# A change to a kernel

A Trainium2 kernel in raw Bass for eight cores. Each change is traced through the code before it is run; then its result is given, and at the end why.

## The inputs

From the reference program:

~~~python
D_MODEL = 1024
BATCH = 1
SEQ = 1024
DEPTH = 1
DEC_BATCH = 1
DEC_SEQ = 64
PAST_LEN = 1024
CHUNK = 64
HEAD_DIM = 64
N_HEADS = (D_MODEL // 2) // HEAD_DIM
ATT_DIM = N_HEADS * HEAD_DIM
CONV_DIM = D_MODEL // 2
CONV_W = 3
MIX_DIM = ATT_DIM + CONV_DIM
IN_DIM = 4 * ATT_DIM + N_HEADS + 4 * CONV_DIM
SPLIT_POINTS = (ATT_DIM, 2 * ATT_DIM, 3 * ATT_DIM, 4 * ATT_DIM, 4 * ATT_DIM + N_HEADS,
                4 * ATT_DIM + N_HEADS + CONV_DIM, 4 * ATT_DIM + N_HEADS + 2 * CONV_DIM,
                4 * ATT_DIM + N_HEADS + 3 * CONV_DIM)
Q_BLOCK = 128
ATTN_SCALE = HEAD_DIM ** -0.5
EPS = 1e-6
NEG = -1e30
kernel_name = "fox_shortconv_parallel_hybrid_step"
_drawn_inputs = setup_inputs
def setup_inputs(seed: int = 0) -> dict:
    key = jax.random.key(seed)
    ks = jax.random.split(key, 16)
    f32 = jnp.float32
    x_prompt = jax.random.normal(ks[0], (BATCH, SEQ, D_MODEL), f32)
    x_sample = jax.random.normal(ks[1], (DEC_BATCH, DEC_SEQ, D_MODEL), f32)
    cache_k = jax.random.normal(ks[2], (DEPTH, DEC_BATCH, PAST_LEN, N_HEADS, HEAD_DIM), f32)
    cache_v = jax.random.normal(ks[3], (DEPTH, DEC_BATCH, PAST_LEN, N_HEADS, HEAD_DIM), f32)
    cache_logf = jax.nn.log_sigmoid(3.0 + jax.random.normal(ks[4], (DEPTH, DEC_BATCH, PAST_LEN, N_HEADS), f32))
    state_conv = 0.5 * jax.random.normal(ks[5], (DEPTH, DEC_BATCH, CONV_W - 1, CONV_DIM), f32)
    norm_g = 1.0 + 0.01 * jax.random.normal(ks[6], (DEPTH, D_MODEL), f32)
    w_in = jax.random.normal(ks[7], (DEPTH, D_MODEL, IN_DIM), f32) * D_MODEL ** -0.5
    b_f = jax.random.uniform(ks[8], (DEPTH, N_HEADS), f32, minval=1.0, maxval=6.0)
    q_norm_g = 1.0 + 0.01 * jax.random.normal(ks[9], (DEPTH, HEAD_DIM), f32)
    k_norm_g = 1.0 + 0.01 * jax.random.normal(ks[10], (DEPTH, HEAD_DIM), f32)
    conv_w = jax.random.normal(ks[11], (DEPTH, CONV_W, CONV_DIM), f32) * CONV_W ** -0.5
    att_out_g = 1.0 + 0.01 * jax.random.normal(ks[12], (DEPTH, ATT_DIM), f32)
    conv_out_g = 1.0 + 0.01 * jax.random.normal(ks[13], (DEPTH, CONV_DIM), f32)
    w_out = jax.random.normal(ks[14], (DEPTH, MIX_DIM, D_MODEL), f32) * (0.5 * MIX_DIM ** -0.5)
    return {"x_prompt": x_prompt, "x_sample": x_sample, "cache_k": cache_k, "cache_v": cache_v,
            "cache_logf": cache_logf, "state_conv": state_conv, "norm_g": norm_g, "w_in": w_in,
            "b_f": b_f, "q_norm_g": q_norm_g, "k_norm_g": k_norm_g, "conv_w": conv_w,
            "att_out_g": att_out_g, "conv_out_g": conv_out_g, "w_out": w_out}
def setup_inputs(seed=0):
    import zlib
    import numpy as np
    out = dict(_drawn_inputs(seed))
    spreads = {}
    factors = {'cache_logf': 27.115,
     'state_conv': 9.285,
     'norm_g': 3.817,
     'q_norm_g': 8.0,
     'k_norm_g': 5.107,
     'att_out_g': 64.0,
     'conv_out_g': 64.0}
    for name, (base, spread) in spreads.items():
        noise = np.random.default_rng([zlib.crc32(name.encode()), seed]).standard_normal(out[name].shape)
        drawn = base * np.exp(spread * noise) if base else spread * noise
        out[name] = __import__('jax').numpy.asarray(drawn.astype(out[name].dtype))
    for name, factor in factors.items():
        out[name] = (out[name] * factor).astype(out[name].dtype)
    return out
~~~

## The kernel

This version passes the check below. Parts that the changes do not touch are left out, as marked.

~~~python
from contextlib import ExitStack
import concourse.bass as bass
from concourse import mybir
ALU = mybir.AluOpType
ACT = mybir.ActivationFunctionType
AX = mybir.AxisListType.X
F32 = mybir.dt.float32
F32R = mybir.dt.float32r
BF16 = mybir.dt.bfloat16
NCORES = 8
P = 128
DM = 1024
KD = DM // P
NH = 8
HD = 64
AD = NH * HD
CD = 512
# ... lines 18 to 28 stand in the diff
HALO = 2
OC = HALO + P + HALO + QS
YC = OC - HALO
S0 = P + HALO
KVF = 2 * AD + NH
CHUNKS = [(0, 320), (320, 640), (640, KVF)]
K_A, K_B = 320, 192
V_B = 128
V_C = AD - V_B
NOWN = 24
KINDS = [("q", j) for j in range(CJ)] + [(k, j) for j in range(CJ) for k in "ChB"] + [("g", j) for j in range(CJ)] + [
# ... lines 40 to 42 left out
SMALL = {}
for _name, _n in (("gx", KD), ("gq", 1), ("gk", 1), ("gk_row", HD), ("ga_g", CJ), ("gc_g", CJ), ("tap", CJ * 3), ("past", CJ * 2),
# ... lines 45 to 60 stand in the diff
        LIMIT = 229368
        def region(first, end=LIMIT):
            spot = [first]
            def put(name, shape, dt):
                size = 2 if dt == BF16 else 4
                for n in shape[1:]:
                    size *= n
                t = nc.alloc_sbuf_tensor_at(name, shape, dt, offset=spot[0])
                spot[0] += (size + 31) // 32 * 32
                assert spot[0] <= end, (name, spot[0], end)
                return t
            return put, spot
        put, spot = region(16512)
        squares_f = put("squares_f", [P, 2 * P], F32)
        ident, upto_f = squares_f[:, 0:P], squares_f[:, P:2 * P]
# ... lines 76 to 81 left out
        eps_c = put("eps_c", [P, 1], F32)
        warm = put("warm", [P, 1], F32)
        small_f = put("small_f", [P, NSMALL], F32)
        gx, gq, gk, gk_row, ga_g, gc_g, tap, past, b_bc, vis, bias = (small_f[:, c0:c0 + n] for c0, n in SMALL.values())
# ... lines 86 to 90 left out
        x_ss = put("x_ss", [P, NT], F32)
        x_rms = put("x_rms", [P, NT], F32)
        x_inv = put("x_inv", [P, NT], F32)
        k_eps = put("k_eps", [P, NT], F32)
        k_ss = put("k_ss", [P, NT, NH], F32)
        k_rms = put("k_rms", [P, NT, NH], F32)
        k_inv = put("k_inv", [P, NT, NH], F32)
        lf = put("lf", [P, NB, NH], F32)
        fx = put("fx", [P, NT, NH], F32)
        f1 = put("f1", [P, NT, NH], F32)
        f2 = put("f2", [P, NT, NH], F32)
        f3 = put("f3", [P, NT, NH], F32)
# ... lines 103 to 111 left out
        q_f = scratch[:, 0:CJ * YC].rearrange("p (j n) -> p j n", j=CJ)
        q_sq = scratch[:, CJ * YC:2 * CJ * YC].rearrange("p (j n) -> p j n", j=CJ)
        gates, _ = region(own_at, spot[0])
# ... lines 115 to 122 left out
        conv, _ = region(conv_at, spot[0])
# ... lines 124 to 127 left out
        qp_hi = put("qp_hi", [P, NH, P], F32R)
        qp_lo = put("qp_lo", [P, NH, P], F32R)
        qs = put("qs", [P, CJ, QUAD], F32)
        kt = put("kt", [P, NH, SEQ], F32R)
# ... lines 132 to 140 stand in the diff
        keys_end = spot[0]
        w_raw = put("w_raw", [P, RAW, KVF], F32)
        ring_at = spot[0]
        ring = put("ring", [P, SLOTS - RAW, KD * P], F32)
        early, _ = region(ring_at + KD * P * 4, spot[0])
        xr1 = early("xr1", [P, KD * P], F32)
        xo = early("xo", [P, KD, OC], F32)
        first = spot[0]
        put, spot = region(first)
        w_hi = put("w_hi", [P, KD, KVF], F32R)
        w_lo = put("w_lo", [P, KD, KVF], F32R)
        xh = put("xh", [P, 2, KD * 2 * P], F32R)
        xr0 = put("xr0", [P, KD * P], F32)
        xt = put("xt", [P, DM], F32)
        k_out = k_sq
        put, spot = region(first)
# ... lines 157 to 162 left out
        before = put("before", [P, NB, NH], F32)
        neg_c = put("neg_c", [P, NB, NH], F32)
# ... lines 165 to 171 stand in the diff
        att_t = put("att_t", [P, CJ, YC], F32)
        a_inv = put("a_inv", [P, YC], F32)
        att_g = put("att_g", [P, CJ, YC], F32)
        y_out = put("y_out", [P, NOUT, YC], F32)
        put, _ = region(sums_at, sums_end)
        y_sum = put("y_sum", [P, 3, YC], F32)
        ps = ctx.enter_context(nc.psum_tensor("ps", [P, 8, 512], F32))
        sem = lambda name: ctx.enter_context(nc.semaphore(name))
# ... lines 180 to 182 left out
        x_loaded = [sem("x_loaded_0"), sem("x_loaded_1")]
        xt_loaded = sem("xt_loaded")
# ... lines 185 to 191 left out
        k_stored = sem("k_stored")
        v_stored = sem("v_stored")
# ... lines 194 to 196 left out
        consts_made = sem("consts_made")
        pads_made = sem("pads_made")
# ... lines 199 to 204 left out
        x_low_made = sem("x_low_made")
        x_squared = sem("x_squared")
        x_rooted = sem("x_rooted")
        x_inverted = sem("x_inverted")
# ... lines 209 to 216 stand in the diff
        k_taken = sem("k_taken")
        vf_taken = sem("vf_taken")
# ... lines 219 to 225 stand in the diff
        z_folded = sem("z_folded")
        a_folded = sem("a_folded")
# ... lines 228 to 230 left out
        block_made = sem("block_made")
        block_taken = sem("block_taken")
# ... lines 233 to 236 left out
        q_high_made = sem("q_high_made")
        q_ready = sem("q_ready")
# ... lines 239 to 273 left out
        out_z_put = sem("out_z_put")
        out_a_made = sem("out_a_made")
# ... lines 276 to 295 stand in the diff
            return (b + RAW) % SLOTS
        def block(b):
# ... lines 298 to 310 left out
        def score_bank(i):
            return 0 if i % 2 else 3
# ... lines 313 to 323 stand in the diff
            dve = C_GROUPS[g][3]
            return (c_taken_dve if dve else c_taken_act), sum(C_GROUPS[n][3] == dve for n in range(g + 1))
        program = ctx.enter_context(nc.Block())
        @program.sync
        def _(sp):
            def load_x(p):
# ... lines 330 to 343 stand in the diff
                sp.dma_start(w_raw[:, k % RAW, :], w_kvf[:, k, :]).then_inc(raw_loaded[k % RAW], 16)
            def load_block(b):
                i = slot(b)
                if b >= SLOTS:
                    sp.wait_ge(*block_used(b - SLOTS))
                elif i < RAW:
                    sp.wait_ge(w_low_made, KD)
                elif i == RAW + 1:
                    sp.wait_ge(x_low_made, 2)
                elif i > RAW + 1:
                    sp.wait_ge(own_normed, 1)
                sp.dma_start(block(b), w_blocks[b]).then_inc(block_loaded[i], 16)
# ... lines 356 to 367 left out
            sp.dma_start(masks_f[:, :], masks).then_inc(consts_loaded, 16)
# ... lines 369 to 374 left out
            load_xt(1)
            load_block(1)
# ... lines 377 to 394 stand in the diff
                cols = slice(half * 512, (half + 1) * 512)
                sp.dma_start(ckt[:, :, cols], cached_kt[:, :, cols]).then_inc(cache_k_loaded[half], 16)
            sp.dma_start(cv[:, :, :], cached_v).then_inc(cache_v_loaded, 16)
            sp.wait_ge(k_gained, 2)
            sp.dma_start(k_own, k_out[:, :]).then_inc(k_stored, 16)
            sp.wait_ge(vf_taken, NT)
            sp.dma_start(v_own, v_sb[:, OWN, :]).then_inc(v_stored, 16)
            load_block(NOWN + 3)
            sp.dma_start(y_out[:, :, :], x_own[:, :, HALO:OC]).then_inc(residual_loaded, 16)
# ... lines 404 to 421 left out
        def _(act):
            def x_high(p):
                act.wait_ge(x_loaded[p % 2], 16 * (p // 2 + 1))
                if p >= 2:
                    act.wait_ge(chunk_made, 3 * (p - 1))
                k0 = XK if p < 2 else 0
                act.copy(x_view(p)[:, k0:KD, 0, :], x_raw(p)[:, k0:KD, :]).then_inc(x_high_made, 1)
            def x_first(p):
                act.wait_ge(x_first_loaded[p], 16)
                act.copy(x_view(p)[:, 0:XK, 0, :], x_raw(p)[:, 0:XK, :]).then_inc(x_first_high, 1)
            def w_high(k, c0=0, c1=KVF):
                act.wait_ge(raw_loaded[k % RAW], 16 * (k // RAW + 1))
                act.activation(w_hi[:, k, c0:c1], w_raw[:, k % RAW, c0:c1], ACT.Copy, scale=gx[:, k:k + 1]).then_inc(
# ... lines 435 to 500 stand in the diff
            w_high(0, 0, W_FIRST)
            x_first(0)
# ... lines 503 to 523 left out
            take_vf(0)
            square_a(1)
# ... lines 526 to 556 stand in the diff
                if p == 3:
                    act.wait_ge(block_taken, CJ)
                    act.activation(q_sq, q_f, ACT.Square).then_inc(q_squared, 1)
                if p == 5:
                    act.wait_ge(q_scaled, 1)
                    for odd, (r, other) in enumerate(HALVES):
                        for to in (r, other):
                            ins = act.copy(qp_hi[to, odd:NH:2, :], q_f[r, :, 0:P])
                    ins.then_inc(q_high_made, 1)
# ... lines 566 to 634 left out
            act.activation(a_inv[:, :], ps[:, 6, 0:YC], ACT.Sqrt, scale=1.0 / AD, bias=eps_c[:, :]).then_inc(a_rooted, 1)
        @program.gpsimd
        def _(pool):
# ... lines 638 to 650 stand in the diff
                    pool.wait_ge(own_folded, n)
                pool.tensor_tensor(own_sq[:, 0:half, :], own_sq[:, 0:half, :], own_sq[:, half:2 * half, :], ALU.add).then_inc(own_folded, 1)
            def fold(squares, folded, ready):
                for j in range(1, CJ):
# ... lines 655 to 657 left out
                    pool.tensor_tensor(squares[:, 0, :], squares[:, 0, :], squares[:, j, :], ALU.add).then_inc(folded, 1)
# ... lines 659 to 667 left out
        def _(dve):
            done = [0]
            def link(ins):
                done[0] += 1
                ins.then_inc(dve_chain, 1)
                dve.wait_ge(dve_chain, done[0])
            def x_low(p):
                dve.wait_ge(x_high_made, p + 1)
                v = x_view(p)
                ks = slice(XK if p < 2 else 0, KD)
                dve.tensor_tensor(v[:, ks, 1, :], x_raw(p)[:, ks, :], v[:, ks, 0, :].bitcast(F32), ALU.subtract).then_inc(x_low_made, 1)
            def x_first(p):
                dve.wait_ge(x_first_high, p + 1)
                v = x_view(p)
                dve.tensor_tensor(v[:, 0:XK, 1, :], x_raw(p)[:, 0:XK, :], v[:, 0:XK, 0, :].bitcast(F32), ALU.subtract).then_inc(x_first_low, 1)
            def w_lower(k, c0=0, c1=KVF):
                high, low, n = (w_high_made, w_low_made, k + 1) if c1 == KVF else (w_first_high, w_first_low, 1)
                dve.wait_ge(high, n)
                dve.scalar_tensor_tensor(out=w_lo[:, k, c0:c1], in0=w_raw[:, k % RAW, c0:c1], scalar=gx[:, k:k + 1],
# ... lines 687 to 733 stand in the diff
                got = ps[:, own_bank(b), 0:cols.stop - cols.start]
                dve.wait_ge(block_made, b + 1)
                if kind in "qag":
                    to = {"q": q_f, "a": ga, "g": gc}[kind]
                    dve.tensor_copy(to[:, j, :], got).then_inc(block_taken, 1)
                if kind == "C":
                    dve.tensor_copy(c_sb[:, :], got).then_inc(block_taken, 1)
                    dve.wait_ge(block_taken, b + 1)
                if kind == "h":
                    dve.tensor_tensor(u_sb[:, :], got, c_sb[:, :], ALU.mult).then_inc(block_taken, 1)
                    dve.wait_ge(block_taken, b + 1)
                    s = slice(HALO + P, HALO + P + HALO)
                    link(dve.tensor_tensor(u_sb[:, s], u_sb[:, s], past[:, j, :], ALU.add))
                    dve.tensor_copy(u_last[:, j, 0:2], u_sb[:, P:P + HALO]).then_inc(u_kept, 1)
                    dve.tensor_copy(u_last[:, j, 2:4], u_sb[:, OC - HALO:OC]).then_inc(u_kept, 1)
                    link(dve.tensor_scalar(y_cv[:, :], u_sb[:, 0:YC], tap[:, j, 0:1], None, ALU.mult))
                    for n in (1, 2):
                        link(dve.scalar_tensor_tensor(out=y_cv[:, :], in0=u_sb[:, n:n + YC], scalar=tap[:, j, n:n + 1],
                                                      in1=y_cv[:, :], op0=ALU.mult, op1=ALU.add))
                if kind == "B":
                    dve.tensor_tensor(z[:, j, :], got, y_cv[:, :], ALU.mult).then_inc(block_taken, 1)
                    dve.wait_ge(block_taken, b + 1)
            def own_norm(k0, k1):
                for k in range(k0, k1):
                    ins = dve.scalar_tensor_tensor(out=ho[:, k, :], in0=xo[:, k, :], scalar=gx[:, k:k + 1], in1=r_own[:, :],
                                                   op0=ALU.mult, op1=ALU.mult)
# ... lines 760 to 766 stand in the diff
                for j in range(CJ):
                    for half in range(2):
                        r = slice(half * HD, (half + 1) * HD)
                        ins = dve.tensor_scalar(qs[r, j, half * QS:(half + 1) * QS], q_f[r, j, S0:YC], gq_new[r, :], None, ALU.mult)
                ins.then_inc(q_ready, 1)
                dve.tensor_scalar(q_f[:, :, 0:P], q_f[:, :, 0:P], gq_prompt[:, :], None, ALU.mult).then_inc(q_scaled, 1)
            dve.memset(eps_c[:, :], EPS).then_inc(consts_made, 1)
# ... lines 774 to 799 left out
            dve.tensor_copy(sel_s[:, :], masks_f[:, P + NS:MASKS]).then_inc(consts_made, 1)
            k_sum(0)
            x_low(2)
            k_norm(0)
            k_sum(1)
# ... lines 805 to 849 stand in the diff
            link(dve.reciprocal(f1[:, :, :], f4[:, :, :]))
            link(dve.tensor_scalar(f4[:, :, :], f4[:, :, :], -1.0, None, ALU.add))
# ... lines 852 to 860 stand in the diff
            take_block(23)
# ... lines 862 to 964 left out
            def finish(n):
# ... lines 966 to 970 left out
                else:
                    dve.wait_ge(y_made, n - 2)
                    link(dve.tensor_tensor(y_sum[:, n % 3, :], ps[:, A_BANKS[n], 0:YC], a_inv[:, :], ALU.mult))
                    dve.tensor_tensor(y_out[:, n, :], y_out[:, n, :], y_sum[:, n % 3, :], ALU.add).then_inc(y_last_made, 1)
# ... lines 975 to 977 left out
        def _(pe):
            def product(out, a_hi, a_lo, b_hi_, b_lo_, first, last):
                pe.matmul(out, a_hi, b_hi_, start=first, stop=False)
# ... lines 981 to 1003 stand in the diff
                for k in range(KD):
# ... lines 1005 to 1024 stand in the diff
                cols = own_cols(KINDS[b][0])
                out = ps[:, own_bank(b), 0:cols.stop - cols.start]
# ... lines 1027 to 1030 left out
            def own(b):
                if b == 0:
                    pe.wait_ge(own_normed, 1)
                elif b in (2, 3):
                    pe.wait_ge(k_taken, 4)
                elif b >= 4:
                    pe.wait_ge(block_taken, b - 1)
                own_block(b)
# ... lines 1039 to 1041 left out
            for k in range(KD):
# ... lines 1043 to 1046 left out
                for p in range(2):
# ... lines 1048 to 1051 left out
                    for c in range(3):
# ... lines 1053 to 1055 left out
                        if k == KD - 1:
                            m.then_inc(chunk_made, 1)
                if k == 3:
                    pe.wait_ge(own_folded, 3)
# ... lines 1060 to 1097 stand in the diff
            turn_k(LAST)
            own(23)
            pe.wait_ge(q_ready, 1)
# ... lines 1101 to 1170 left out
            def weigh_sample(part):
# ... lines 1172 to 1174 left out
                for b in range(CJ * part, CJ * part + CJ):
                    for j in range(CJ):
                        rows_j = slice(j * QUAD, (j + 1) * QUAD)
                        pe.matmul(ps[rows_j, 2, 0:P], pt_s[:, b, rows_j], cv[:, b, j * P:(j + 1) * P], start=b == 0, stop=False)
                if part:
# ... lines 1180 to 1186 stand in the diff
                    pe.wait_ge(p_taken_dve, 2 * p + 2)
                    if p >= 2:
# ... lines 1189 to 1191 left out
                c0 = p % 2 * 2 * P
# ... lines 1193 to 1272 left out
def kernel(**inputs):
# ... lines 1274 to 1277 left out
    x, xs, w = a["x_prompt"][0], a["x_sample"][0], a["w_in"][0]
    f0 = 4 * AD
    col = {"q": 0, "a": 3 * AD, "B": f0 + NH, "C": f0 + NH + CD, "h": f0 + NH + 2 * CD, "g": f0 + NH + 3 * CD}
    def by_row_block(m):
        return np.ascontiguousarray(m.reshape(KD, P, -1).transpose(1, 0, 2))
# ... lines 1283 to 1286 left out
    for branch, m in OUT_ITEMS:
        rows = slice(CJ, KD) if branch == "z" else slice(0, CJ)
        blocks.append(np.concatenate([outs[2 * m][:, rows], outs[2 * m + 1][:, rows]], axis=1))
# ... lines 1290 to 1296 stand in the diff
        "cached_v": a["cache_v"][0, 0].reshape(PB, P, AD).transpose(1, 0, 2),
        "cached_lf": a["cache_logf"][0, 0].reshape(PB, P, NH).transpose(1, 0, 2),
# ... lines 1299 to 1305 left out
    masks = np.zeros((P, MASKS), np.float32)
    masks[:, 0:P] = np.where(q[None, :] > q[:, None], hidden, z32)
# ... lines 1308 to 1334 stand in the diff
        mine["small"] = np.concatenate([{**gains, **slots}[n].reshape(P, -1) for n in SMALL], axis=1)
        maps.append({f"in_{n}": np.ascontiguousarray(v) for n, v in {**shared, **mine}.items()})
# ... lines 1337 to 1341 left out
    res = run_bass_kernel_spmd(nc, maps, core_ids=list(range(NCORES))).results
    get = lambda n: [np.asarray(r[f"out_{n}"]) for r in res]
# ... lines 1344 to 1350 stand in the diff
~~~

## The check

Each version is built for the chip and then run in the instruction-level simulator with its race detector on. The run must end, and the outputs must be finite and agree with the reference within bounds. A version can fail by a data race, a semaphore race, a deadlock, NaN or inf, wrong values, a read of memory that it has not written, or a refusal by the build. The simulator fills memory that was never written with NaN and refuses most reads of bytes that still belong to an earlier tile.

## Change 1, to the kernel above

~~~diff
--- before.py
+++ after.py
@@ -18,11 +18,11 @@
 CJ = CD // P
 SEQ = 1024
 NS = 64
-QS = NS // NCORES
+QS = 10
 PAST = 1024
 PB = SEQ // P
 OWN = PB - 1
-NT = PB + 1
+NT = PB
 NEW = PB
 NB = 2 * PB + 1
 EPS = 1e-6
@@ -45,16 +45,17 @@
                   ("b_bc", NH), ("vis", NB), ("bias", NB)):
     SMALL[_name] = (sum(n for _, n in SMALL.values()), _n)
 NSMALL = sum(n for _, n in SMALL.values())
-TILES = [0, 1, PB] + list(range(2, PB))
+TILES = list(range(PB))
 XK = 2
 W_FIRST = CHUNKS[0][1]
 HALVES = [(slice(0, HD), slice(HD, P)), (slice(HD, P), slice(0, HD))]
 WARM = 12
 QUAD = 32
 MASKS = P + NS + P
+K_NEW_IN = 6
 RAW = 3
 SLOTS = RAW + 4
-def build(nc, x_tiles, x_sample_t, x_rows, x_sample_rows, x_own, w_kvf, w_blocks, small, squares, masks, cached_kt, cached_v,
+def build(nc, x_tiles, x_rows, x_own, w_kvf, w_blocks, small, squares, masks, cached_kt, cached_v,
           cached_lf, y_t, k_own, v_own, lf_own, k_new, v_new, lf_new, last_u):
     ctx = ExitStack()
     with ctx:
@@ -132,9 +133,7 @@
         kt_new = put("kt_new", [P, CJ, NS], F32)
         v_at = spot[0]
         v_sb = put("v_sb", [P, NT, AD], F32)
-        halves, _ = region(v_at + 5 * AD * 4, v_at + PB * AD * 4)
-        s_part = halves("s_part", [NS, KVF - 2 * K_A], F32)
-        s_whole = halves("s_whole", [NS, KVF], F32)
+        k_fresh = region(v_at + K_NEW_IN * AD * 4, v_at + PB * AD * 4)[0]("k_fresh", [NS, AD], F32)
         keys_at = spot[0]
         k_sq = put("k_sq", [P, AD], F32)
         kn = put("kn", [P, 2, AD], F32)
@@ -165,7 +164,7 @@
         neg_c2 = put("neg_c2", [P, NB, NH, 2], F32)
         p_s = put("p_s", [P, PAST + NS], F32)
         sums_end = spot[0]
-        pt_s = put("pt_s", [P, NT, P], F32)
+        pt_s = put("pt_s", [P, PB + 1, P], F32)
         prob = put("prob", [P, 2, SEQ], F32)
         pt = put("pt", [P, 2, PB, 2, P], F32)
         o_s = put("o_s", [P, P], F32)
@@ -209,8 +208,6 @@
         w_high_made = sem("w_high_made")
         w_low_made = sem("w_low_made")
         chunk_made = sem("chunk_made")
-        halves_taken = sem("halves_taken")
-        halves_added = sem("halves_added")
         k_squared = sem("k_squared")
         k_summed = sem("k_summed")
         k_rooted = sem("k_rooted")
@@ -219,7 +216,6 @@
         k_turned = sem("k_turned")
         kt_high_made = sem("kt_high_made")
         kt_low_made = sem("kt_low_made")
-        kt_new_made = sem("kt_new_made")
         k_gained = sem("k_gained")
         own_squared = sem("own_squared")
         own_folded = sem("own_folded")
@@ -276,20 +272,13 @@
         y_normed = sem("y_normed")
         y_last_made = sem("y_last_made")
         y_made = sem("y_made")
-        def rows(t):
-            return P if t < PB else NS
-        NEW_AT = TILES.index(PB)
         LAST = NT - 1
         def chunk_bank(p, c):
             return 3 + c if p == 1 else c
         CHUNK_ORDER = [(0, 1, 2)] * LAST + [(2, 0, 1)]
         def chunks_made(p, c):
             return 3 * p + CHUNK_ORDER[p].index(c) + 1
-        def keys_turned(p):
-            if p == NEW_AT:
-                return kt_new_made, 1
-            return kt_low_made, p + 1 if p < NEW_AT else p
-        OWN_AT = {1: [0, 1], 2: [2], **{p: list(range(3 * p - 6, 3 * p - 3)) for p in range(3, LAST)}, LAST: list(range(18, NOWN))}
+        OWN_AT = {1: [0, 1], **{p: list(range(3 * p - 4, 3 * p - 1)) for p in range(2, LAST)}, LAST: list(range(17, NOWN))}
         def own_bank(b):
             return 6 + b if b < 2 else 3 + b % 2
         def slot(b):
@@ -313,11 +302,9 @@
         Z_BANKS = [2, 2, 2, 2, 3, 4, 2, 0]
         A_BANKS = [3, 4, 2, 0, 1, 5, 3, 4]
         def x_view(p):
-            n = rows(TILES[p])
-            return xh[:, p % 2, 0:KD * 2 * n].rearrange("p (k s n) -> p k s n", s=2, n=n)
+            return xh[:, p % 2, :].rearrange("p (k s n) -> p k s n", s=2, n=P)
         def x_raw(p):
-            n = rows(TILES[p])
-            return (xr1 if p == 1 else xr0)[:, 0:KD * n].rearrange("p (k n) -> p k n", n=n)
+            return (xr1 if p == 1 else xr0)[:, :].rearrange("p (k n) -> p k n", n=P)
         C_GROUPS = [(8, 12, 2, False), (12, 16, 0, True), (16, 17, 1, False), (0, 4, 3, False), (4, 8, 4, True)]
         S_BANK = 5
         def c_taken(g):
@@ -330,14 +317,14 @@
                 t = TILES[p]
                 if p >= 2:
                     sp.wait_ge(x_low_made, p if p > 2 else 1)
-                sp.dma_start(x_raw(p), x_tiles[t] if t < PB else x_sample_t).then_inc(x_loaded[p % 2], 16)
+                sp.dma_start(x_raw(p), x_tiles[t]).then_inc(x_loaded[p % 2], 16)
             def load_x_part(p, k0, k1, loaded):
                 sp.dma_start(x_raw(p)[:, k0:k1, :], x_tiles[TILES[p]][:, k0:k1, :]).then_inc(loaded, 16)
             def load_xt(p):
                 t = TILES[p]
                 if p:
                     sp.wait_ge(x_squared, p)
-                sp.dma_start(xt[0:rows(t), :], x_rows[t * P:(t + 1) * P, :] if t < PB else x_sample_rows).then_inc(xt_loaded, 16)
+                sp.dma_start(xt[:, :], x_rows[t * P:(t + 1) * P, :]).then_inc(xt_loaded, 16)
             def load_w(k):
                 if k >= RAW:
                     sp.wait_ge(w_low_made, k - RAW + 1)
@@ -377,18 +364,20 @@
             load_xt(2)
             sp.dma_start(lf[:, NEW + 1:NB, :], cached_lf).then_inc(cache_lf_loaded, 16)
             load_block(2)
+            load_block(3)
+            load_block(4)
             for p in range(2, LAST):
-                load_block(3 * p - 3)
+                load_block(3 * p - 1)
                 load_x(p + 1)
-                load_block(3 * p - 2)
+                load_block(3 * p)
                 load_xt(p + 1)
-                load_block(3 * p - 1)
-                if p == NEW_AT + 1:
+                load_block(3 * p + 1)
+                if p == 3:
                     sp.wait_ge(k_gained, 1)
-                    sp.dma_start(k_new, s_whole[:, 0:AD]).then_inc(k_stored, 16)
-                    sp.wait_ge(vf_taken, NEW_AT + 1)
-                    sp.dma_start(v_new, v_sb[0:NS, NEW, :]).then_inc(v_stored, 16)
-            for b in range(3 * LAST - 3, NOWN + 3):
+                    sp.dma_start(k_new, k_fresh[:, :]).then_inc(k_stored, 16)
+                    sp.wait_ge(vf_taken, 1)
+                    sp.dma_start(v_new, v_sb[0:NS, 0, :]).then_inc(v_stored, 16)
+            for b in range(3 * LAST - 1, NOWN + 3):
                 load_block(b)
             sp.wait_ge(chunk_made, 3 * NT)
             for half in (1, 0):
@@ -435,66 +424,50 @@
                     w_high_made if c1 == KVF else w_first_high, 1)
             def tok(p):
                 t = TILES[p]
-                r = rows(t)
                 act.wait_ge(xt_loaded, 16 * (p + 1))
-                act.activation(xt[0:r, :], xt[0:r, :], ACT.Square, accum_out=x_ss[0:r, t:t + 1]).then_inc(x_squared, 1)
+                act.activation(xt[:, :], xt[:, :], ACT.Square, accum_out=x_ss[:, t:t + 1]).then_inc(x_squared, 1)
                 act.wait_ge(x_squared, p + 1)
-                act.activation(x_rms[0:r, t:t + 1], x_ss[0:r, t:t + 1], ACT.Sqrt, scale=1.0 / DM, bias=eps_c[0:r, :]).then_inc(x_rooted, 1)
+                act.activation(x_rms[:, t:t + 1], x_ss[:, t:t + 1], ACT.Sqrt, scale=1.0 / DM, bias=eps_c[:, :]).then_inc(x_rooted, 1)
             def chunk_ready(p, c):
-                if p == NEW_AT:
-                    act.wait_ge(halves_added, c + 1)
-                else:
-                    act.wait_ge(chunk_made, chunks_made(p, c))
+                act.wait_ge(chunk_made, chunks_made(p, c))
             def chunk_view(p, c):
                 c0, c1 = CHUNKS[c]
-                return s_whole[:, c0:c1] if p == NEW_AT else ps[:, chunk_bank(p, c), 0:c1 - c0]
+                return ps[:, chunk_bank(p, c), 0:c1 - c0]
             def square_a(p):
-                r = rows(TILES[p])
                 chunk_ready(p, 0)
                 if p:
                     act.wait_ge(k_summed, p)
-                act.activation(k_sq[0:r, 0:K_A], chunk_view(p, 0), ACT.Square)
+                act.activation(k_sq[:, 0:K_A], chunk_view(p, 0), ACT.Square)
             def square_b(p):
                 t = TILES[p]
-                r = rows(t)
                 bank = chunk_view(p, 1)
                 chunk_ready(p, 1)
-                act.activation(k_sq[0:r, K_A:AD], bank[:, 0:K_B], ACT.Square).then_inc(k_squared, 1)
+                act.activation(k_sq[:, K_A:AD], bank[:, 0:K_B], ACT.Square).then_inc(k_squared, 1)
                 act.wait_ge(x_inverted, p + 1)
-                act.activation(v_sb[0:r, t, 0:V_B], bank[:, K_B:K_B + V_B], ACT.Copy, scale=x_inv[0:r, t:t + 1])
+                if t == K_NEW_IN:
+                    act.wait_ge(k_stored, 16)
+                act.activation(v_sb[:, t, 0:V_B], bank[:, K_B:K_B + V_B], ACT.Copy, scale=x_inv[:, t:t + 1])
             def k_root(p):
                 t = TILES[p]
-                r = rows(t)
                 act.wait_ge(k_summed, p + 1)
                 act.wait_ge(x_inverted, p + 1)
-                act.activation(k_rms[0:r, t, :], k_ss[0:r, t, :], ACT.Sqrt, scale=1.0 / HD, bias=k_eps[0:r, t:t + 1]).then_inc(k_rooted, 1)
+                act.activation(k_rms[:, t, :], k_ss[:, t, :], ACT.Sqrt, scale=1.0 / HD, bias=k_eps[:, t:t + 1]).then_inc(k_rooted, 1)
             def take_vf(p):
                 t = TILES[p]
-                r = rows(t)
                 bank = chunk_view(p, 2)
                 chunk_ready(p, 2)
                 act.wait_ge(x_inverted, p + 1)
-                if t == NEW:
-                    act.wait_ge(pads_made, 4)
-                act.activation(v_sb[0:r, t, V_B:AD], bank[:, 0:V_C], ACT.Copy, scale=x_inv[0:r, t:t + 1])
-                act.activation(fx[0:r, t, :], bank[:, V_C:V_C + NH], ACT.Copy, scale=x_inv[0:r, t:t + 1]).then_inc(vf_taken, 1)
-            def take_halves(c):
-                act.wait_ge(chunk_made, chunks_made(NEW_AT, c))
-                c0, c1 = CHUNKS[c]
-                if c:
-                    act.wait_ge(halves_added, c)
-                act.copy(s_part[:, 0:c1 - c0], ps[NS:P, chunk_bank(NEW_AT, c), 0:c1 - c0]).then_inc(halves_taken, 1)
+                act.activation(v_sb[:, t, V_B:AD], bank[:, 0:V_C], ACT.Copy, scale=x_inv[:, t:t + 1])
+                act.activation(fx[:, t, :], bank[:, V_C:V_C + NH], ACT.Copy, scale=x_inv[:, t:t + 1]).then_inc(vf_taken, 1)
             def kt_high(p):
                 t = TILES[p]
                 act.wait_ge(k_turned, p + 1)
                 bank = ps[:, 5, :].rearrange("p (j n) -> p j n", j=CJ)
-                if t < PB:
-                    for odd, (r, _) in enumerate(HALVES):
-                        ins = act.copy(kt[r, odd:NH:2, t * P:(t + 1) * P], bank[r])
-                    ins.then_inc(kt_high_made, 1)
-                else:
-                    act.wait_ge(consts_made, 2)
-                    act.copy(kt_new[:, :, :], bank[:, :, 0:NS]).then_inc(kt_new_made, 1)
+                if p == 0:
+                    act.activation(kt_new[:, :, :], bank[:, :, 0:NS], ACT.Copy, scale=gk[:, :])
+                for odd, (r, _) in enumerate(HALVES):
+                    ins = act.copy(kt[r, odd:NH:2, t * P:(t + 1) * P], bank[r])
+                ins.then_inc(kt_high_made, 1)
             act.wait_ge(consts_made, 1)
             act.activation(warm[:, :], eps_c[:, :], ACT.Sqrt)
             act.wait_ge(small_loaded, 16)
@@ -526,31 +499,24 @@
             square_b(1)
             k_root(1)
             take_vf(1)
-            kt_high(0)
             tok(2)
-            x_high(3)
-            take_halves(0)
-            take_halves(1)
-            square_a(NEW_AT)
-            square_b(NEW_AT)
-            kt_high(1)
-            take_halves(2)
-            k_root(NEW_AT)
-            tok(3)
-            take_vf(NEW_AT)
-            for p in range(NEW_AT + 1, LAST):
-                b = OWN_AT[p][0]
-                x_high(p + 1)
+            for p in range(2, LAST):
+                if p > 2:
+                    x_high(p + 1)
                 square_a(p)
                 if p == 4:
                     act.wait_ge(q_summed, 2)
                     for n in range(2):
                         act.activation(q_sq[:, 2 * n:2 * n + 2, :], ps[:, 6 + n, 0:2 * YC].rearrange("p (j n) -> p j n", n=YC), ACT.Sqrt,
                                        scale=1.0 / HD, bias=eps_c[:, :]).then_inc(q_rooted, 1)
-                kt_high(p - 1)
-                if TILES[p] == 5:
-                    act.wait_ge(k_stored, 16)
-                square_b(p)
+                if p == 2:
+                    kt_high(0)
+                    x_high(3)
+                    square_b(2)
+                    kt_high(1)
+                else:
+                    kt_high(p - 1)
+                    square_b(p)
                 k_root(p)
                 tok(p + 1)
                 take_vf(p)
@@ -638,13 +604,12 @@
             pool.memset(ones_f[:, :], 1.0).then_inc(pads_made, 1)
             pool.memset(qs[:, :, :], 0.0).then_inc(pads_made, 1)
             pool.memset(lf[:, NEW, :], 0.0).then_inc(pads_made, 1)
-            pool.memset(fx[:, NEW, :], 0.0).then_inc(pads_made, 1)
             pool.memset(head_ones[:, :], 0.0).then_inc(pads_made, 1)
             pool.memset(qp_lo[:, :, :].bitcast(F32), 0.0).then_inc(pads_made, 1)
-            pool.wait_ge(pads_made, 6)
+            pool.wait_ge(pads_made, 5)
             pool.memset(head_ones[0:HD, 0:HD], 1.0).then_inc(pads_made, 1)
             pool.memset(head_ones[HD:P, HD:P], 1.0).then_inc(pads_made, 1)
-            pool.wait_ge(pads_made, 8)
+            pool.wait_ge(pads_made, 7)
             pool.wait_ge(own_squared, 1)
             for n, half in enumerate((CJ, 2, 1)):
                 if n:
@@ -687,47 +652,39 @@
                                          in1=w_hi[:, k, c0:c1].bitcast(F32), op0=ALU.mult, op1=ALU.subtract).then_inc(low, 1)
             def tok(p):
                 t = TILES[p]
-                r = rows(t)
                 dve.wait_ge(x_rooted, p + 1)
-                dve.tensor_scalar(k_eps[0:r, t:t + 1], x_ss[0:r, t:t + 1], EPS / DM, EPS * EPS, ALU.mult, ALU.add)
-                dve.reciprocal(x_inv[0:r, t:t + 1], x_rms[0:r, t:t + 1]).then_inc(x_inverted, 1)
+                dve.tensor_scalar(k_eps[:, t:t + 1], x_ss[:, t:t + 1], EPS / DM, EPS * EPS, ALU.mult, ALU.add)
+                dve.reciprocal(x_inv[:, t:t + 1], x_rms[:, t:t + 1]).then_inc(x_inverted, 1)
             def k_sum(p):
                 t = TILES[p]
-                r = rows(t)
                 dve.wait_ge(k_squared, p + 1)
-                dve.tensor_reduce(k_ss[0:r, t, :], k_sq[0:r, :].rearrange("p (h d) -> p h d", h=NH), AX, ALU.add).then_inc(k_summed, 1)
+                dve.tensor_reduce(k_ss[:, t, :], k_sq[:, :].rearrange("p (h d) -> p h d", h=NH), AX, ALU.add).then_inc(k_summed, 1)
             def k_norm(p):
                 t = TILES[p]
-                r = rows(t)
                 heads = lambda a: a.rearrange("p (h d) -> p h d", d=HD)
                 dve.wait_ge(k_rooted, p + 1)
-                link(dve.reciprocal(k_inv[0:r, t, :], k_rms[0:r, t, :]))
+                link(dve.reciprocal(k_inv[:, t, :], k_rms[:, t, :]))
                 if p >= 2:
                     dve.wait_ge(k_turned, p - 1)
                 na = K_A // HD
                 for c, (h0, h1) in enumerate(((0, na), (na, NH))):
-                    src = s_whole[:, h0 * HD:h1 * HD] if t == NEW else ps[:, chunk_bank(p, c), 0:(h1 - h0) * HD]
-                    dve.tensor_tensor(heads(kn[0:r, p % 2, h0 * HD:h1 * HD]), heads(src),
-                                      k_inv[0:r, t, h0:h1].unsqueeze(2).to_broadcast([r, h1 - h0, HD]), ALU.mult).then_inc(k_taken, 1)
-                if t >= OWN:
+                    src = ps[:, chunk_bank(p, c), 0:(h1 - h0) * HD]
+                    dve.tensor_tensor(heads(kn[:, p % 2, h0 * HD:h1 * HD]), heads(src),
+                                      k_inv[:, t, h0:h1].unsqueeze(2).to_broadcast([P, h1 - h0, HD]), ALU.mult).then_inc(k_taken, 1)
+                if t in (0, OWN):
                     dve.wait_ge(k_taken, 2 * p + 2)
-                    out = k_out[:, :] if t == OWN else s_whole[:, 0:AD]
-                    dve.tensor_tensor(heads(out), heads(kn[0:r, p % 2, :]),
+                    out = k_out if t == OWN else k_fresh
+                    r = P if t == OWN else NS
+                    dve.tensor_tensor(heads(out[:, :]), heads(kn[0:r, p % 2, :]),
                                       gk_row[0:r, :].unsqueeze(1).to_broadcast([r, NH, HD]), ALU.mult).then_inc(k_gained, 1)
-            def add_halves(c):
-                c0, c1 = CHUNKS[c]
-                dve.wait_ge(halves_taken, c + 1)
-                dve.tensor_tensor(s_whole[:, c0:c1], ps[0:NS, chunk_bank(NEW_AT, c), 0:c1 - c0], s_part[:, 0:c1 - c0],
-                                  ALU.add).then_inc(halves_added, 1)
             def kt_low(p):
                 t = TILES[p]
-                if t < PB:
-                    dve.wait_ge(kt_high_made, keys_turned(p)[1])
-                    bank = ps[:, 5, :].rearrange("p (j n) -> p j n", j=CJ)
-                    cols = slice(t * P, (t + 1) * P)
-                    for odd, (r, other) in enumerate(HALVES):
-                        ins = dve.tensor_tensor(kt[other, odd:NH:2, cols], bank[r], kt[r, odd:NH:2, cols].bitcast(F32), ALU.subtract)
-                    ins.then_inc(kt_low_made, 1)
+                dve.wait_ge(kt_high_made, p + 1)
+                bank = ps[:, 5, :].rearrange("p (j n) -> p j n", j=CJ)
+                cols = slice(t * P, (t + 1) * P)
+                for odd, (r, other) in enumerate(HALVES):
+                    ins = dve.tensor_tensor(kt[other, odd:NH:2, cols], bank[r], kt[r, odd:NH:2, cols].bitcast(F32), ALU.subtract)
+                ins.then_inc(kt_low_made, 1)
             def take_block(b):
                 kind, j = KINDS[b]
                 cols = own_cols(kind)
@@ -760,7 +717,7 @@
                 if k1 == KD:
                     ins.then_inc(own_normed, 1)
             def q_norm():
-                dve.wait_ge(pads_made, 4)
+                dve.wait_ge(pads_made, 3)
                 dve.wait_ge(q_rooted, 2)
                 link(dve.reciprocal(q_sq, q_sq))
                 link(dve.tensor_tensor(q_f, q_f, q_sq, ALU.mult))
@@ -805,45 +762,45 @@
             k_norm(1)
             take_block(0)
             take_block(1)
-            kt_low(0)
             tok(2)
-            x_low(3)
-            add_halves(0)
-            add_halves(1)
-            k_sum(NEW_AT)
-            take_block(2)
-            kt_low(1)
-            add_halves(2)
-            k_norm(NEW_AT)
-            tok(3)
-            for p in range(NEW_AT + 1, LAST):
+            for p in range(2, LAST):
                 b = OWN_AT[p][0]
-                x_low(p + 1)
-                take_block(b)
-                kt_low(p - 1)
-                k_sum(p)
-                take_block(b + 1)
+                if p == 2:
+                    kt_low(0)
+                    take_block(b)
+                    x_low(3)
+                    k_sum(p)
+                    take_block(b + 1)
+                    kt_low(1)
+                else:
+                    x_low(p + 1)
+                    if p == 6:
+                        dve.wait_ge(q_high_made, 1)
+                        dve.wait_ge(pads_made, 7)
+                        for odd, (r, _) in enumerate(HALVES):
+                            ins = dve.tensor_tensor(qp_lo[r, odd:NH:2, :], q_f[r, :, 0:P], qp_hi[r, odd:NH:2, :].bitcast(F32),
+                                                    ALU.subtract)
+                        ins.then_inc(q_ready, 1)
+                    take_block(b)
+                    kt_low(p - 1)
+                    k_sum(p)
+                    take_block(b + 1)
                 k_norm(p)
                 tok(p + 1)
                 if p == 4:
                     q_norm()
                 take_block(b + 2)
-                if p == 6:
-                    dve.wait_ge(q_high_made, 1)
-                    dve.wait_ge(pads_made, 8)
-                    for odd, (r, _) in enumerate(HALVES):
-                        ins = dve.tensor_tensor(qp_lo[r, odd:NH:2, :], q_f[r, :, 0:P], qp_hi[r, odd:NH:2, :].bitcast(F32), ALU.subtract)
-                    ins.then_inc(q_ready, 1)
             dve.wait_ge(vf_taken, NT)
             link(dve.tensor_tensor(fx[:, :, :], fx[:, :, :], b_bc[:, :].unsqueeze(1).to_broadcast([P, NT, NH]), ALU.add))
             link(dve.tensor_scalar(f2[:, :, :], fx[:, :, :], -1.0, None, ALU.mult))
             dve.tensor_tensor(f1[:, :, :], fx[:, :, :], f2[:, :, :], ALU.min).then_inc(f_step, 1)
+            take_block(17)
+            kt_low(LAST - 1)
             take_block(18)
-            kt_low(LAST - 1)
+            k_sum(LAST)
             take_block(19)
-            k_sum(LAST)
+            k_norm(LAST)
             take_block(20)
-            k_norm(LAST)
             take_block(21)
             dve.wait_ge(f_step, 3)
             link(dve.tensor_scalar(f4[:, :, :], f2[:, :, :], 1.0, None, ALU.add))
@@ -852,9 +809,9 @@
             link(dve.tensor_tensor(f4[:, :, :], f2[:, :, :], f4[:, :, :], ALU.subtract))
             link(dve.tensor_tensor(f4[:, :, :], f4[:, :, :], f1[:, :, :], ALU.mult))
             link(dve.tensor_tensor(f3[:, :, :], f3[:, :, :], f4[:, :, :], ALU.add))
-            dve.wait_ge(pads_made, 4)
+            dve.wait_ge(pads_made, 3)
             dve.scalar_tensor_tensor(out=lf[:, 0:PB, :], in0=fx[:, 0:PB, :], scalar=0.0, in1=f3[:, 0:PB, :], op0=ALU.min, op1=ALU.subtract)
-            dve.scalar_tensor_tensor(out=lf[0:NS, NEW, :], in0=fx[0:NS, NEW, :], scalar=0.0, in1=f3[0:NS, NEW, :], op0=ALU.min,
+            dve.scalar_tensor_tensor(out=lf[0:NS, NEW, :], in0=fx[0:NS, 0, :], scalar=0.0, in1=f3[0:NS, 0, :], op0=ALU.min,
                                      op1=ALU.subtract).then_inc(lf_made, 1)
             kt_low(LAST)
             take_block(22)
@@ -981,23 +938,14 @@
                 pe.matmul(out, a_hi, b_lo_, start=False, stop=False)
                 return pe.matmul(out, a_lo, b_hi_, start=False, stop=last)
             def chunk(p, c, k):
-                t = TILES[p]
-                r = rows(t)
                 c0, c1 = CHUNKS[c]
                 x = x_view(p)
                 w = slice(c0, c1)
-                if t < PB:
-                    out = ps[0:r, chunk_bank(p, c), 0:c1 - c0]
-                    return product(out, x[:, k, 0, :], x[:, k, 1, :], w_hi[:, k, w], w_lo[:, k, w], k == 0, k == KD - 1)
-                both = x[:, k].rearrange("p s n -> p (s n)")
-                out = ps[:, chunk_bank(p, c), 0:c1 - c0]
-                pe.matmul(out, both, w_hi[:, k, w], start=k == 0, stop=False)
-                return pe.matmul(out, both, w_lo[:, k, w], start=False, stop=k == KD - 1)
+                return product(ps[:, chunk_bank(p, c), 0:c1 - c0], x[:, k, 0, :], x[:, k, 1, :], w_hi[:, k, w], w_lo[:, k, w],
+                               k == 0, k == KD - 1)
             def chunk_whole(p, c):
                 before_p = 0 if p == 2 else p - 1
-                if before_p == NEW_AT:
-                    pe.wait_ge(halves_added, c + 1)
-                elif c < 2:
+                if c < 2:
                     pe.wait_ge(k_taken, 2 * before_p + c + 1)
                 else:
                     pe.wait_ge(vf_taken, before_p + 1)
@@ -1005,20 +953,14 @@
                     m = chunk(p, c, k)
                 m.then_inc(chunk_made, 1)
             def turn_k(p):
-                r = rows(TILES[p])
                 if p == 0:
                     pe.wait_ge(vf_taken, 2)
                     pe.wait_ge(consts_loaded, 32)
                 else:
-                    pe.wait_ge(*keys_turned(p - 1))
-                src = kn[0:r, p % 2, :]
-                if p == NEW_AT:
-                    pe.wait_ge(k_gained, 1)
-                    src = s_whole[:, 0:AD]
-                else:
-                    pe.wait_ge(k_taken, 2 * p + 2)
+                    pe.wait_ge(kt_low_made, p)
+                pe.wait_ge(k_taken, 2 * p + 2)
                 for j in range(CJ):
-                    m = pe.transpose(ps[:, 5, j * P:j * P + r], src[:, j * P:(j + 1) * P], ident[0:r, 0:r])
+                    m = pe.transpose(ps[:, 5, j * P:(j + 1) * P], kn[:, p % 2, j * P:(j + 1) * P], ident)
                 m.then_inc(k_turned, 1)
             def own_block(b):
                 w = block(b).rearrange("p (k n) -> p k n", k=KD)
@@ -1060,38 +1002,34 @@
                     pe.matmul(ps[:, 6, 0:OC], ones_f[:, :], own_sq[:, 0, :], start=True, stop=True).then_inc(own_summed, 1)
             own(0)
             own(1)
-            pe.wait_ge(x_low_made, NEW_AT + 1)
-            chunk_whole(NEW_AT, 0)
-            turn_k(0)
-            chunk_whole(NEW_AT, 1)
-            own(2)
-            turn_k(1)
-            chunk_whole(NEW_AT, 2)
-            for p in range(NEW_AT + 1, LAST):
+            for p in range(2, LAST):
                 b = OWN_AT[p][0]
                 pe.wait_ge(x_low_made, p + 1)
                 chunk_whole(p, 0)
                 own(b)
                 if p == 4:
                     pe.wait_ge(q_squared, 1)
-                    pe.wait_ge(pads_made, 8)
+                    pe.wait_ge(pads_made, 7)
                     for n in range(2):
                         pe.matmul(ps[:, 6 + n, 0:2 * YC], head_ones[:, :], q_sq[:, 2 * n:2 * n + 2, :].rearrange("p j n -> p (j n)"),
                                   start=True, stop=True).then_inc(q_summed, 1)
-                turn_k(p - 1)
+                turn_k(0 if p == 2 else p - 1)
                 chunk_whole(p, 1)
                 own(b + 1)
+                if p == 2:
+                    turn_k(1)
                 chunk_whole(p, 2)
                 own(b + 2)
             pe.wait_ge(x_low_made, NT)
             chunk_whole(LAST, 2)
-            own(18)
+            own(17)
             turn_k(LAST - 1)
             pe.wait_ge(z_folded, CJ - 1)
             pe.matmul(ps[:, 7, 0:YC], ones_f[:, :], z_sq[:, 0, :], start=True, stop=True).then_inc(z_summed, 1)
             chunk_whole(LAST, 0)
+            own(18)
+            chunk_whole(LAST, 1)
             own(19)
-            chunk_whole(LAST, 1)
             own(20)
             own(21)
             own(22)
@@ -1180,7 +1118,7 @@
                     pe.wait_ge(p_taken_act, 1)
                     for j in range(CJ):
                         rows_j = slice(j * QUAD, (j + 1) * QUAD)
-                        m = pe.matmul(ps[rows_j, 2, 0:P], pt_s[0:NS, NEW, rows_j], v_sb[0:NS, NEW, j * P:(j + 1) * P], start=False, stop=True)
+                        m = pe.matmul(ps[rows_j, 2, 0:P], pt_s[0:NS, NEW, rows_j], v_sb[0:NS, 0, j * P:(j + 1) * P], start=False, stop=True)
                     m.then_inc(sample_weighed, 1)
             def weigh(p, part):
                 if part == 0:
@@ -1290,7 +1228,6 @@
     q, z32 = np.arange(P), np.float32(0)
     hidden = np.float32(-1e30)
     shared = {
-        "x_sample_t": by_row_block(xs.T), "x_sample_rows": xs,
         "w_kvf": by_row_block(np.concatenate([w[:, AD:3 * AD], w[:, f0:f0 + NH]], axis=1)),
         "w_blocks": np.stack(blocks).reshape(NOWN + NOUT, P, KD * P),
         "cached_kt": a["cache_k"][0, 0].reshape(PAST, CJ, P).transpose(2, 1, 0),
@@ -1308,27 +1245,32 @@
     row = np.arange(P)
     row_used = row % QUAD < 2 * QS
     row_head = row // QUAD * 2 + row % QUAD // QS
+    fresh = np.concatenate([xs, xs])
+    last_core = NCORES - 1
     for n in range(2 * NH):
         masks[n, P + NS:MASKS] = np.where(row_used & (row_head == n // 2), np.float32(1), z32)
     maps = []
     for c in range(NCORES):
-        order = [b for b in range(PB) if b != c] + [c]
+        tile_0 = x[0:P] if c == last_core else fresh
+        order = [b for b in range(PB - 1) if b != c][c == last_core:] + [c]
+        tiles = [tile_0] + [x[b * P:(b + 1) * P] for b in order]
+        q0 = min(c * QS, NS - QS)
         own_x = np.zeros((OC, DM), np.float32)
         own_x[HALO:HALO + P] = x[c * P:(c + 1) * P]
-        own_x[HALO + S0:] = xs[c * QS:(c + 1) * QS]
+        own_x[HALO + S0:] = xs[q0:q0 + QS]
         state = np.zeros_like(a["state_conv"][0, 0])
         if c:
             own_x[0:HALO] = x[c * P - HALO:c * P]
-            own_x[HALO + P:HALO + S0] = xs[c * QS - HALO:c * QS]
+            own_x[HALO + P:HALO + S0] = xs[q0 - HALO:q0]
         else:
             state = a["state_conv"][0, 0]
-        seen = np.array([b <= c for b in order] + [True] * (NB - PB))
+        seen = np.array([c == last_core] + [b <= c for b in order] + [True] * (NB - PB))
         mine = {
-            "x_tiles": np.stack([by_row_block(x[b * P:(b + 1) * P].T) for b in order]),
-            "x_rows": np.concatenate([x[b * P:(b + 1) * P] for b in order]),
+            "x_tiles": np.stack([by_row_block(t.T) for t in tiles]),
+            "x_rows": np.concatenate(tiles),
             "x_own": by_row_block(own_x.T), "masks": masks.copy(),
         }
-        after = np.arange(NS)[None, :] > c * QS + row[:, None] % QS
+        after = np.arange(NS)[None, :] > q0 + row[:, None] % QUAD % QS
         mine["masks"][:, P:P + NS] = np.where(after & row_used[:, None], hidden, z32)
         slots = {"past": by_channel(state), "vis": np.broadcast_to(seen.astype(np.float32), (P, NB)),
                  "bias": np.broadcast_to(np.where(seen, z32, hidden), (P, NB))}
@@ -1344,7 +1286,8 @@
     y = [m.transpose(2, 1, 0).reshape(YC, DM) for m in get("y_t")]
     last = get("last_u")[-1].transpose(2, 1, 0).reshape(4, CD)
     heads = lambda m: m.reshape(1, 1, -1, NH, HD)
-    return (np.concatenate([m[0:P] for m in y])[None], np.concatenate([m[S0:] for m in y])[None],
+    y_new = np.concatenate([m[S0:] for m in y[0:last_core - 1]] + [y[last_core - 1][S0 + (last_core * QS - NS):]])
+    return (np.concatenate([m[0:P] for m in y])[None], y_new[None],
             heads(np.concatenate(get("k_own"))), heads(np.concatenate(get("v_own"))),
             np.concatenate(get("lf_own")).reshape(1, 1, SEQ, NH), last[0:2].reshape(1, 1, 2, CD),
             heads(get("k_new")[0]), heads(get("v_new")[0]), get("lf_new")[0].reshape(1, 1, NS, NH), last[2:4].reshape(1, 1, 2, CD))
~~~

### Trace

1. Hunks in diff order.
- Constants: `QS` 8 to 10, `NT` 9 to 8; so `OC`=142, `YC`=140.
- `TILES`=0..7; `K_NEW_IN`=6; two inputs dropped from `build`.
- SBUF: `s_part`/`s_whole` go, `k_fresh` lies over `v_sb` slot 6; `pt_s` keeps 9 slots.
- Semaphores `halves_taken`, `halves_added`, `kt_new_made` go.
- `LAST`=7; `OWN_AT` becomes p=2: 2,3,4 up to p=6: 14,15,16, then 17..23.
- `x_view`/`x_raw` always 128 wide.
- SP: loads reordered; k_new and v_new stored at p==3.
- ACT: row slicing dropped; `kt_high(0)` also writes `kt_new`; `k_stored` wait at tile 6; new p==2 order.
- Pool: `fx` memset removed, `pads_made` total 8 to 7.
- DVE: `k_fresh` made at t==0; the `qp_lo` subtraction moves ahead of `take_block(14)`; last phase shifted by one block.
- PE: sample special case removed; new order at p==2 and `LAST`.
- Host: tile 0 is `[xs, xs]` on cores 0..6 and prompt block 0 on core 7; masks, `seen` and output joining follow.

2. Host tiles. For c=3, `order` is 0,1,2,4,5,6,3: seven tiles plus tile 0 make eight, with the own block at slot 7. For c=7, `range(7)` loses its first entry: 1..6, then 7, with block 0 in tile 0. `seen` has 1+7+9=17 entries, equal to `NB`. Tile 0 on cores 0..6 gets vis 0 and bias -1e30, the same treatment as any hidden block, and its values are finite. Core 7 sees block 0 in place. Visible blocks stay ascending, so the decay sums keep their order.

3. Do the sample queries cover 64 tokens once? Cores 0..5 give 60. Core 6 has `q0 = min(60, 54)` = 54 and contributes columns from `S0 + 6`, tokens 60..63. Core 7's sample rows attend to prompt block 0 as if new, but `y[0:last_core - 1]` and `y[last_core - 1]` never take them. `last_u` comes from core 7, whose last two own columns are xs[62:64], with halo 52,53: right. Rows in a quadrant are 0..9 and 10..19; `row % QUAD % QS` is needed because 32 is not a multiple of 10, and it is used. Rows 20..31 are excluded by `row_used` and their `qs` columns stay zero.

4. Is `kt_new` scaled alike? Before, the transposed source was `s_whole` after `gk_row`. Now `kn`, without gain, is transposed and `ACT.Copy, scale=gk[:, :]` applies the gain per partition, each partition being a head dimension. The host filling of `gk` is left out; its slot is one [P,1] column. The ACTIVATE form with a [P,1] pointer scale reading PSUM is legal. `small_loaded` was waited for at the start of ACT. Only columns 0:NS are kept, the first copy of xs.
The dropped `consts_made, 2` wait: `kt_high(0)` waits `k_turned` 1, PE waited `k_taken` 2, and `k_norm(0)` stands after the `sel_s` copy on DVE, whose queue the Trainium skill calls strict FIFO. The copy precedes the write on that path.

5. `k_fresh` is 64 by 512 floats, 2048 B, exactly slot 6 of `v_sb`. Writer: `k_norm(0)`, after `k_taken` 2, incrementing `k_gained` to 1. SP at p==3 waits for that and stores, raising `k_stored` to 16. ACT at p=6 waits for `k_stored` 16 before `v_sb[:, 6, 0:V_B]`; `take_vf(6)` follows on ACT. Could the `k_own` store supply the 16? It needs `k_gained` 2, made at p=7, after ACT passed that wait. Full 16 means all data landed. The v_new store reads slot 0 after `vf_taken` 1; slot 0 is written once.

6. `pads_made`: printed memsets are ones_f, qs, lf, head_ones, qp_lo, giving 5, then two more, 7. Waits of 3 in `q_norm` and before `lf` cover qs and lf, Pool's first three. The waits of 7 cover head_ones and qp_lo. `fx` NEW no longer exists; `lf[0:NS, NEW]` reads `fx[0:NS, 0]`, rows NS..127 keep the memset zero.

7. First trip, p=2.
PE: `chunk_whole(2,0)` needs `k_taken` 1 and `x_low_made` 3; `own(2)` bank 3 needs `k_taken` 4; `turn_k(0)` bank 5 needs `vf_taken` 2; chunk 1 needs `k_taken` 2; `own(3)` bank 4; `turn_k(1)` needs `kt_low_made` 1; chunk 2 needs `vf_taken` 1; `own(4)` bank 3 needs `block_taken` 3.
ACT: `square_a(2)`, `kt_high(0)`, `x_high(3)`, `square_b(2)`, `kt_high(1)`, `k_root(2)`.
DVE: `kt_low(0)`, `take_block(2)`, `x_low(3)`, `k_sum(2)`, `take_block(3)`, `kt_low(1)`, `k_norm(2)`.
Is there a cycle? `kt_low(0)` needs only `kt_high(0)`; `x_low(3)` needs `x_high(3)`, before `square_b(2)` on ACT; `k_sum(2)` needs `square_b(2)`, which needs PE chunk 1, before `turn_k(1)`; `turn_k(1)` needs `kt_low(0)`, done. No cycle. Bank 5 is read by three ACT operations and then DVE before `turn_k(1)` overwrites it, through `kt_high_made` and `kt_low_made`.

8. Ring. Blocks 2,3 go to slots 5,6 after `own_normed`; xo now ends at 4096+4096+4544=12736 B of 16384, still covered by that wait. Blocks 4,5,6 go to slots 0,1,2 after `w_low_made` 8. At SP p=2, block 7 waits on block 0's use. p=3 loads 8,9,10 and needs blocks 1,2,3 used, all by PE p=2; `load_x(4)` needs `x_low_made` 4, made at DVE p=2. p=4 loads 11..13, needing 4..6, used by PE p=3. p=6 loads 17..19; then 20..26; 27 stands later. No gap and no cycle.

9. q path. Blocks 0..3 are taken by DVE p=2; ACT p==3 squares; PE p==4 follows `own(8)`, which needed `block_taken` 7, so banks 6 and 7 are free; `q_norm` at p=4; ACT p=5 makes `qp_hi`. Block 16 is a g block, copied to `gc` in the `gates` region, which may overlap `q_f`; it now arrives at p=6 rather than 7. The moved `qp_lo` subtraction stands before it on DVE and waits `q_high_made`, so both readers of `q_f` are finished.

10. Last trip. PE: chunk(7,2) needs `vf_taken` 7, `own(17)` needs `block_taken` 16, `turn_k(6)`, then `z_folded` 3. Block 15 was taken at p=6, so z is complete. chunk 0, `own(18)`, chunk 1, `own(19)`; `own(20)` needs `take_block(18)`, `own(21)` needs `take_block(19)` after `k_sum(7)`, which needs chunk 1, already issued. `own(22)` needs 20, after `k_norm(7)`. `turn_k(7)` needs `kt_low_made` 7 and `k_taken` 16; `own(23)` needs 21. `kt_low(7)` precedes `take_block(22)` and depends on `turn_k(7)`, not on block 22 being taken. ACT's printed order fits; its final stretch is left out.

11. Space and shapes. `v_sb` alone frees 2048 B; each [P,4,YC] grows 32 B. Two halves of `YC` take 280 columns of a bank. `scratch`, `gates` and `conv` sizes are left out. Uses of removed names in left-out lines cannot be judged.

12. Nothing printed breaks order, bounds or values. The riskiest new access is `k_fresh` inside `v_sb` slot 6, closed by `if t == K_NEW_IN` and its `k_stored` wait; next is the early `gc` write, closed by the moved subtraction. The remaining doubt is the left-out region sizes and final ACT waits. The forecast is a pass.

Verdict before the run: it passes the check (chance of passing: 77 in 100).

### Result

The version passed the check. It also gave the right result on a Trainium2 chip.

## Why change 1 passed

A near version failed with a data race:

~~~text
RaceCondition: Single-core race (core 0)
READ(scratch_80) without proper synchronization with prior op WRITE(gc_81) which is DVE instruction #144, but this READ is only synchronized with DVE instructions through #139.
Prior Instruction I-904 : DVE TensorCopy wait:S[block_made]>=17 out=[dt.float32@gc_81_set:[[560, 128], [1, 140]]] in=[dt.float32@ps_set+1536:[[4096, 128], [1, 140]]]  update:S[block_taken]++1
Current Instruction I-907 : DVE TensorTensor wait:S[pads_made]>=7 out=[dt.float32r@qp_lo_92_set:[[1024, 64], [256, 4], [1, 128]]] in=[dt.float32@scratch_80_set:[[1136, 64], [140, 4], [1, 128]], dt.float32@qp_hi_91_set:[[1024, 64], [256, 4], [1, 128]]] op=AluOpType.subtract 
~~~

From that version to this one:

~~~diff
--- before.py
+++ after.py
@@ -775,4 +775,11 @@
                 else:
                     x_low(p + 1)
+                    if p == 6:
+                        dve.wait_ge(q_high_made, 1)
+                        dve.wait_ge(pads_made, 7)
+                        for odd, (r, _) in enumerate(HALVES):
+                            ins = dve.tensor_tensor(qp_lo[r, odd:NH:2, :], q_f[r, :, 0:P], qp_hi[r, odd:NH:2, :].bitcast(F32),
+                                                    ALU.subtract)
+                        ins.then_inc(q_ready, 1)
                     take_block(b)
                     kt_low(p - 1)
@@ -784,10 +791,4 @@
                     q_norm()
                 take_block(b + 2)
-                if p == 6:
-                    dve.wait_ge(q_high_made, 1)
-                    dve.wait_ge(pads_made, 7)
-                    for odd, (r, _) in enumerate(HALVES):
-                        ins = dve.tensor_tensor(qp_lo[r, odd:NH:2, :], q_f[r, :, 0:P], qp_hi[r, odd:NH:2, :].bitcast(F32), ALU.subtract)
-                    ins.then_inc(q_ready, 1)
             dve.wait_ge(vf_taken, NT)
             link(dve.tensor_tensor(fx[:, :, :], fx[:, :, :], b_bc[:, :].unsqueeze(1).to_broadcast([P, NT, NH]), ALU.add))
~~~

The riskiest place is `q_f` in `scratch`: it must last until `qp_hi` and `qp_lo` are made, while `take_block(16)`, a "g" block, writes `gc` over its bytes. `OWN_AT[6]` is now 14, 15, 16, so that write falls in trip p=6. Before the change trip 6 held 12, 13, 14 and block 16 belonged to trip 7, so a subtraction at the end of trip 6 was early enough.

The near version kept it after `take_block(b + 2)`. Its message says so: `I-904` waits `S[block_made]>=17` and writes `gc_81`; then `I-907` reads `scratch_80`, ordered only through DVE #139 while the write is #144. A wait between them would not have helped, because the bytes would already be gate data.

This version subtracts before `take_block(b)`. `dve.wait_ge(q_high_made, 1)` also puts ACT's reads of `q_f` first, and `take_block(14)`, an "h" block, contains `link` waits between the subtraction and the `gc` write. The moved wait closes no cycle: ACT's p=5 copy needs `q_scaled`, raised in DVE trip 4, and its trip-5 work needs nothing from DVE trip 6. The deciding rule, last read before overwrite, comes from the code and the message.

The trace in hindsight. Step 9 decided it: it found the `gc` write moved to p=6 and the subtraction placed ahead of it. Step 9 could say only "may overlap", because the region lines are left out; the near message shows the overlap, settling that doubt. Its "finished" rested on queue position; the `link` waits inside `take_block(14)` are the firmer support. Step 4 left the host filling of `gk` open, step 10 ACT's last stretch and step 11 the region sizes; the pass in the check and on the chip settles these for this version.

To carry over. When a schedule with one tile fewer moves a block's arrival one trip earlier, check whether its destination reuses the bytes of an older buffer, and that every last read of that buffer still comes before the write.
